# A change to a kernel

A Trainium2 kernel in Tile for eight cores. Each change is traced through the code before it is run; then its result is given, and at the end why.

## The inputs

From the reference program:

~~~python
D_MODEL = 1024
BATCH = 1
SEQ = 512
DEPTH = 1
EPS = 1e-6
CONV_CH = D_MODEL
CONV_K = 31
CONV_PAD = (CONV_K - 1) // 2
ATTN_HEADS = 8
ATTN_DH = 64
ATTN_QK = ATTN_HEADS * 2 * ATTN_DH
ATTN_V = ATTN_HEADS * 2 * ATTN_DH
Q_BLOCK = 128
SGU_WIDTH = D_MODEL
SGU_GROUPS = 8
SGU_GROUP_DIM = SGU_WIDTH // SGU_GROUPS
CHUNK = 128
N_BRANCH = 3
D_FF = 4 * D_MODEL
COL_SIZES = (CONV_CH, CONV_CH, ATTN_QK, ATTN_QK, ATTN_V, SGU_WIDTH, SGU_WIDTH, N_BRANCH * D_MODEL)
SPLITS = tuple(int(s) for s in np.cumsum(COL_SIZES)[:-1])
W_IN_COLS = int(sum(COL_SIZES))
kernel_name = "hybrid_conv_diffattn_sgu_encoder"
_first_inputs = setup_float32
_narrow_inputs = setup_float32
~~~

The reference program's inputs, by name, type and shape, before any split over the cores:

~~~text
x: bfloat16 [1, 512, 1024]
norm_mix_pre: bfloat16 [1, 1024]
norm_mix_post: bfloat16 [1, 1024]
w_in: bfloat16 [1, 1024, 10240]
b_gate: bfloat16 [1, 3072]
conv_w: bfloat16 [1, 31, 1024]
conv_b: bfloat16 [1, 1024]
conv_ln_g: bfloat16 [1, 1024]
conv_ln_b: bfloat16 [1, 1024]
lam_q1: bfloat16 [1, 64]
lam_k1: bfloat16 [1, 64]
lam_q2: bfloat16 [1, 64]
lam_k2: bfloat16 [1, 64]
subln_g: bfloat16 [1, 128]
sgu_ln_g: bfloat16 [1, 1024]
sgu_ln_b: bfloat16 [1, 1024]
sgu_w: bfloat16 [1, 8, 128, 128]
sgu_b: bfloat16 [1, 8, 128]
w_proj_conv: bfloat16 [1, 1024, 1024]
w_proj_attn: bfloat16 [1, 1024, 1024]
w_proj_sgu: bfloat16 [1, 1024, 1024]
w_out: bfloat16 [1, 1024, 1024]
norm_ffn_pre: bfloat16 [1, 1024]
norm_ffn_post: bfloat16 [1, 1024]
w_ffn_up: bfloat16 [1, 1024, 4096]
w_ffn_down: bfloat16 [1, 4096, 1024]
~~~

## The kernel

This version passes the check below.

~~~python
import math
import numpy as np
import ml_dtypes
import concourse.bass as bass
from concourse import mybir
BF = mybir.dt.bfloat16
F32 = mybir.dt.float32
I32 = mybir.dt.int32
ACT = mybir.ActivationFunctionType
ALU = mybir.AluOpType
AX = mybir.AxisListType
P = 128
D = 1024
T = 512
KT = 8
EPS = 1e-6
GROUPS = [list(range(8))]
ALL = ("core_a", "core_b", "hbm")
def input_shard_spec():
    return {
        "x": (None, ALL, None),
        "conv_w": (None, None, ALL),
        "conv_b": (None, ALL),
        "sgu_ln_g": (None, ALL),
        "sgu_ln_b": (None, ALL),
        "sgu_w": (None, ALL, None, None),
        "sgu_b": (None, ALL, None),
        "w_ffn_up": (None, None, ALL),
        "w_ffn_down": (None, ALL, None),
    }
def const_table():
    c = np.zeros((P, 576), np.float32)
    c[:, 0:128] = np.eye(128)
    for p in range(P):
        c[p, 128 + p // 4 * 4:132 + p // 4 * 4] = 1.0
        for q in range(4):
            c[p, 256 + 128 * (p % 16 // 8) + 32 * q + p % 8 * 4 + q] = 1.0
        c[p, 512 + p % 32] = 1.0
    for s in range(4):
        for kk in range(8):
            if 4 * kk + s < 31:
                c[4 * kk + s, 544 + 8 * s + kk] = 1.0
    return c.astype(ml_dtypes.bfloat16)
def kernel(tc, ins, outs):
    nc = tc.nc
    out = outs[0]
    pid_s = nc.sync.partition_id()
    pid_g = nc.gpsimd.partition_id()
    ctab = nc.inline_tensor(const_table(), name="ctab")
    slopes = np.array([8.0 * 2.0 ** -(h + 1) for h in range(8)], np.float32)
    stab = nc.inline_tensor(np.repeat(slopes[:, None], P, 1).copy(), name="stab")
    pool_cm = tc.sbuf_pool(name="sb", bufs=1)
    pool = pool_cm.__enter__()
    work_cm = tc.sbuf_pool(name="wk", bufs=2)
    work = work_cm.__enter__()
    ps_cm = tc.psum_pool(name="ps", bufs=8)
    psum = ps_cm.__enter__()
    ET = mybir.EngineType
    try:
        with tc.manual_schedule(engines={ET.PE, ET.Activation, ET.DVE, ET.SP}):
            body(tc, nc, ins, out, pid_s, pid_g, ctab, stab, pool, work, psum)
    finally:
        ps_cm.__exit__(None, None, None)
        work_cm.__exit__(None, None, None)
        pool_cm.__exit__(None, None, None)
def body(tc, nc, ins, out, pid_s, pid_g, ctab, stab, pool, work, psum):
    V, S, PE, G = nc.vector, nc.scalar, nc.tensor, nc.gpsimd
    def sb(shape, name, dt=BF, tag=None):
        return pool.tile(shape, dt, name=name, tag=tag or name)
    def wk(shape, tag, dt=BF):
        return work.tile(shape, dt, name=tag, tag=tag)
    def ps(shape=(P, 512), dt=F32):
        return psum.tile(list(shape), dt, name="b", tag="b")
    def exchange(dst, src, stream, **kw):
        with tc.collective(replica_groups=GROUPS, shared_outs=[dst], sems=1, stream=stream) as cc:
            inc = cc.remote_dma_broadcast_einops(dst, src, remote_sem=cc.sems[0], **kw)
            cc.wait_inc(cc.sems[0], inc, acquire=[dst])
    xo = sb([64, D], "xo")
    nc.sync.dma_start(out=xo[:], in_=ins["x"][0])
    cst = sb([P, 576], "cst")
    prow0 = sb([8, P], "prow0")
    prowB = sb([32, P], "prowB")
    prowA = sb([36, P], "prowA")
    slope = sb([P, 1], "slope", F32)
    ones = sb([P, 512], "ones")
    warm = sb([P, 1], "warm", F32)
    epsx = sb([P, 1], "epsx", F32)
    V.memset(epsx[:], EPS)
    V.memset(ones[:], 1.0)
    def rows(name):
        return ins[name][0].rearrange("(k p) -> k p", p=P)
    S.activation(out=warm[:], in_=epsx[:], func=ACT.Abs_reciprocal_sqrt)
    S.dma_start(out=cst[:, 0:128], in_=ctab[:, 0:128])
    S.dma_start(out=prow0[:], in_=rows("norm_mix_pre"))
    w_in = ins["w_in"][0].rearrange("(k p) (s c) -> p k s c", p=P, s=10)
    flow = []
    def after(d, other):
        tc.add_manual_dep(d.ins, other.ins.name,
                          mybir.DependencyInfo(mybir.DependencyClass.Sync, mybir.DependencyReason.DATA),
                          reason="short DMA queue")
    hold = []
    def bulk(out, in_, depth=4):
        d = nc.sync.dma_start(out=out, in_=in_)
        if hold:
            after(d, hold.pop())
        elif len(flow) >= depth:
            after(d, flow[-depth])
        flow.append(d)
    def load_win(name, slots, tag=None):
        t = sb([P, KT, len(slots), P], name, tag=tag)
        for j, s0 in enumerate(slots):
            for h in (slice(0, 4), slice(4, 8)):
                bulk(t[:, h, j, :], w_in[:, h, s0, bass.ds(pid_s * P, P)])
        return t
    w_qkv = load_win("w_qkv", (2, 3))
    ident = cst[:, 0:128]
    fold = cst[:, 128:256]
    def rsqrt(y, x, shape, n):
        t = wk(shape, n + "t", I32)
        yi = wk(shape, n + "y", I32)
        cur = yi[:].bitcast(F32)
        a = wk(shape, n + "a", F32)
        ops = [lambda: V.tensor_single_scalar(out=t[:], in_=x.bitcast(I32), scalar=1, op=ALU.logical_shift_right),
               lambda: V.tensor_scalar(out=yi[:], in0=t[:], scalar1=-1.0, scalar2=1597463007.0, op0=ALU.mult, op1=ALU.add)]
        for dst in (cur, y):
            ops += [lambda: V.tensor_tensor(out=a[:], in0=cur, in1=cur, op=ALU.mult),
                    lambda: V.scalar_tensor_tensor(out=a[:], in0=a[:], scalar=-0.5, in1=x, op0=ALU.mult, op1=ALU.mult),
                    lambda dst=dst: V.scalar_tensor_tensor(out=dst, in0=a[:], scalar=1.5, in1=cur, op0=ALU.add, op1=ALU.mult)]
        return ops
    def merge(*chains):
        chains = [list(c) for c in chains]
        while any(chains):
            for c in chains:
                if c:
                    c.pop(0)()
    dummy = ps()
    def spin(n):
        for k in range(n):
            PE.matmul(dummy[:], lhsT=ones[:, 0:128], rhs=ones[:], start=True, stop=True)
    spin(6)
    ssx = sb([64, 2], "ssx", F32)
    rx = sb([64, 1], "rx", F32)
    dgx = sb([64, 64], "dgx")
    pp0 = sb([P, 8], "pp0", F32)
    cuts = (0, 2, 4, 8)
    def pieces(t):
        v = t[:].rearrange("p a b f -> p (a b f)")
        return [v[:, 512 * c0:512 * c1].rearrange("p (r k f) -> p r k f", r=8, f=64) for c0, c1 in zip(cuts, cuts[1:])]
    j1 = wk([P, 512], "sm1")
    V.tensor_tensor_reduce(out=j1[0:64, :], in0=xo[:, 0:512], in1=xo[:, 0:512], scale=1.0, scalar=0.0,
                           op0=ALU.mult, op1=ALU.add, accum_out=ssx[:, 0:1])
    j0 = wk([P, 512], "sm0")
    S.activation(out=j0[0:64, :], in_=xo[:, 512:D], func=ACT.Square, accum_out=ssx[:, 1:2])
    V.tensor_tensor(out=ssx[:, 0:1], in0=ssx[:, 0:1], in1=ssx[:, 1:2], op=ALU.add)
    S.activation(out=rx[:], in_=ssx[:, 0:1], func=ACT.Abs_reciprocal_sqrt, scale=1.0 / D, bias=epsx[0:64, :])
    pp_ps = ps((P, 8), BF)
    PE.transpose(pp_ps[:, :], prow0[:], ident[0:8, 0:8])
    V.tensor_scalar(out=dgx[:], in0=ident[0:64, 0:64], scalar1=rx[:], scalar2=None, op0=ALU.mult)
    V.tensor_copy(out=pp0[:], in_=pp_ps[:])
    h_ps = ps((P, 8, 64))
    for k in range(KT):
        PE.matmul(h_ps[:, k, :], lhsT=xo[:, k * P:(k + 1) * P], rhs=dgx[:], start=True, stop=True)
    spin(5)
    hx = sb([P, 8, 64], "hx")
    hTb = sb([P, 8, 8, 64], "hT", tag="t8a")
    hT = pieces(hTb)
    for i in range(3):
        r = slice(cuts[i], cuts[i + 1])
        hold[:] = [V.tensor_tensor(out=hx[:, r, :], in0=h_ps[:, r, :],
                                   in1=pp0[:, r].unsqueeze(2).to_broadcast([P, cuts[i + 1] - cuts[i], 64]), op=ALU.mult)]
        exchange(hT[i].rearrange("p r k f -> p r (k f)"), hx[:, r, :].rearrange("p k f -> p (k f)"), f"h{i}",
                 repeat="R p f -> S p R f")
    last_hx = hold[0]
    def hk(k):
        i = 0 if k < 2 else 1 if k < 4 else 2
        return hT[i][:, :, k - cuts[i], :]
    def o8(acc):
        return acc[:].rearrange("p (r t) -> p r t", r=8)
    w_zab = load_win("w_zab", (1, 0), tag="t4a")
    w_sv = load_win("w_sv", (6,))
    w_v = load_win("w_v", (4,))
    w_su = load_win("w_su", (5,))
    w_g = sb([P, KT, 3, P], "w_g")
    for h in range(4):
        r = slice(2 * h, 2 * h + 2)
        bulk(w_g[:, r].rearrange("p k j c -> p k (j c)"),
             ins["w_in"][0].rearrange("(k p) n -> p k n", p=P)[:, r, bass.ds(pid_s * 384 + 7168, 384)])
    lamv = sb([P, 4, 64], "lamv")
    after(G.dma_start(out=prowA[0:31, :], in_=ins["conv_w"][0]), last_hx)
    G.dma_start(out=prowA[31:32, :], in_=ins["conv_b"][:, :])
    G.dma_start(out=prowA[32:33, :], in_=ins["subln_g"][:, :])
    for j, n in enumerate(("lam_q1", "lam_k1", "lam_q2", "lam_k2")):
        G.dma_start(out=lamv[:, j, :], in_=ins[n][0].partition_broadcast(P))
    G.dma_start(out=slope[:], in_=stab[bass.ds(pid_g, 1), :].rearrange("a p -> p a"))
    G.dma_start(out=prowA[33:36, :], in_=ins["b_gate"][0, bass.ds(pid_g * 384, 384)].rearrange("(k p) -> k p", p=P))
    dist = sb([P, 896], "dist", F32)
    G.iota(dist[:], pattern=[[-1, 896]], base=384, channel_multiplier=1, allow_small_or_imprecise_dtypes=True)
    G.dma_start(out=cst[:, 128:576], in_=ctab[:, 128:576])
    sgw = sb([P, P], "sgw")
    G.dma_start(out=sgw[:], in_=ins["sgu_w"][0, 0])
    sgg = sb([P, P], "sgg")
    sgb = sb([P, P], "sgb")
    G.dma_start(out=sgg[:], in_=ins["sgu_ln_g"][0].partition_broadcast(P))
    G.dma_start(out=sgb[:], in_=ins["sgu_ln_b"][0].partition_broadcast(P))
    sbrow = sb([1, P], "sbrow")
    G.dma_start(out=sbrow[:], in_=ins["sgu_b"][0])
    G.dma_start(out=prowB[0:8, :], in_=rows("conv_ln_g"))
    G.dma_start(out=prowB[8:16, :], in_=rows("conv_ln_b"))
    G.dma_start(out=prowB[16:24, :], in_=rows("norm_mix_post"))
    G.dma_start(out=prowB[24:32, :], in_=rows("norm_ffn_pre"))
    def load_w(name, src, kt, n, tag=None, depth=4):
        t = sb([P, kt, n], name, tag=tag)
        v = src.rearrange("(k p) c -> p k c", p=P)
        for c in range(0, n, 512):
            for h in range(0, kt, 2):
                bulk(t[:, h:h + 2, c:c + 512], v[:, h:h + 2, c:c + 512], depth)
        return t
    wp_b = load_w("wp_b", ins["w_proj_attn"][0], KT, D)
    wp_c = load_w("wp_c", ins["w_proj_sgu"][0], KT, D)
    wp_a = load_w("wp_a", ins["w_proj_conv"][0], KT, D)
    w_out = load_w("w_out", ins["w_out"][0], KT, D)
    gpo = sb([P, 256], "gpo")
    gsrc = ins["norm_ffn_post"][0]
    nc.sync.dma_start(out=gpo[:], in_=bass.AP(tensor=gsrc.tensor, offset=gsrc.offset, ap=[[0, 32], [256, 4], [1, 256]]))
    w_up = load_w("w_up", ins["w_ffn_up"][0], KT, 512, tag="t8e")
    def tok_mm(acc, i, k, rhs):
        for u in range(2):
            PE.matmul(acc[64 * u:64 * u + 64, i, :], lhsT=hk(k)[:, 2 * i + u, :], rhs=rhs,
                      start=(k == 0), stop=(k == KT - 1), tile_position=(0, 64 * u))
    def zT(w, j):
        acc = ps()
        for k in range(KT):
            PE.matmul(o8(acc), lhsT=w[:, k, j, :], rhs=hk(k), start=(k == 0), stop=(k == KT - 1))
        return acc
    def ztok(w, j):
        acc = ps((P, 4, P))
        for i in range(4):
            for k in range(KT):
                tok_mm(acc, i, k, w[:, k, j, :])
        return acc
    qT = sb([P, T], "qT")
    kTn = sb([P, T], "kTn")
    zq, zk = ps(), ps()
    for i in range(3):
        for acc, j in ((zq, 0), (zk, 1)):
            for k in range(cuts[i], cuts[i + 1]):
                PE.matmul(o8(acc), lhsT=w_qkv[:, k, j, :], rhs=hk(k), start=(k == 0), stop=(k == KT - 1))
    S.activation(out=dist[:], in_=dist[:], func=ACT.Abs, scale=slope[:])
    S.activation(out=warm[:], in_=epsx[:], func=ACT.Exp)
    V.tensor_copy(out=qT[:], in_=zq[:])
    S.activation(out=kTn[:], in_=zk[:], func=ACT.Copy, scale=-1.0)
    pex = [[None, None] for _ in range(4)]
    dg = sb([P, 4, 2, P], "dg")
    zs = sb([P, 4, 2], "zs", F32)
    mx = sb([P, 4, 2], "mx", F32)
    def scores(i):
        c = 384 - i * P
        for j in range(2):
            sps = ps()
            PE.matmul(sps[:], lhsT=qT[64 * j:64 * j + 64, i * P:(i + 1) * P], rhs=kTn[64 * j:64 * j + 64, :],
                      start=True, stop=True)
            sm = wk([P, T], f"sm{j}", F32)
            V.tensor_tensor_reduce(out=sm[:], in0=sps[:], in1=dist[:, c:c + T], scale=0.125, scalar=3.0e38,
                                   op0=ALU.add, op1=ALU.min, accum_out=mx[:, i, j:j + 1])
            stage(2)
            pj = sb([P, T], f"pex{i}{j}", tag=f"e{2*i+j}")
            S.activation(out=pj[:], in_=sm[:], func=ACT.Exp, scale=-1.0, bias=mx[:, i, j:j + 1],
                         accum_out=zs[:, i, j:j + 1])
            pex[i][j] = pj
    pp = sb([P, 36], "pp", F32)
    ppB = sb([P, 32], "ppB", F32)
    dcv = sb([P, 31, 32], "dcv")
    def stage(n):
        for _ in range(n):
            if lam_steps:
                lam_steps.pop(0)()
    zb = ps()
    def zb_part(k0, k1):
        for k in range(k0, k1):
            PE.matmul(o8(zb), lhsT=w_zab[:, k, 0, :], rhs=hk(k), start=(k == 0), stop=(k == KT - 1))
    lam_init = 0.8 - 0.6 * math.exp(-0.3 * 0)
    lprod = sb([P, 2, 64], "lprod", F32)
    lsum = sb([P, 2], "lsum", F32)
    lexp = sb([P, 2], "lexp", F32)
    lw = sb([P, 8], "lw", F32)
    lam, iL, nlam, thr, epsL = (lw[:, j:j + 1] for j in (0, 1, 2, 3, 4))
    V.tensor_tensor(out=lprod[:], in0=lamv[:, 0:4:2, :], in1=lamv[:, 1:4:2, :], op=ALU.mult)
    V.tensor_reduce(out=lsum[:], in_=lprod[:], axis=AX.X, op=ALU.add)
    S.activation(out=lexp[:], in_=lsum[:], func=ACT.Exp)
    lam_steps = [
        lambda: V.tensor_tensor(out=lam, in0=lexp[:, 0:1], in1=lexp[:, 1:2], op=ALU.subtract),
        lambda: V.tensor_scalar(out=lam, in0=lam, scalar1=lam_init, scalar2=None, op0=ALU.add),
        lambda: V.tensor_scalar(out=nlam, in0=lam, scalar1=-1.0, scalar2=None, op0=ALU.mult),
        lambda: V.tensor_tensor(out=iL, in0=lam, in1=nlam, op=ALU.max),
        lambda: V.tensor_scalar(out=iL, in0=iL, scalar1=1.0, scalar2=None, op0=ALU.max),
        lambda: V.reciprocal(out=iL, in_=iL),
        lambda: V.tensor_tensor(out=nlam, in0=nlam, in1=iL, op=ALU.mult),
        lambda: V.tensor_scalar(out=thr, in0=iL, scalar1=1.8446743e19, scalar2=None, op0=ALU.mult),
        lambda: V.tensor_tensor(out=thr, in0=thr, in1=thr, op=ALU.mult),
        lambda: V.tensor_scalar(out=epsL, in0=iL, scalar1=iL, scalar2=EPS, op0=ALU.mult, op1=ALU.mult),
        lambda: V.tensor_scalar(out=epsL, in0=epsL, scalar1=1e-30, scalar2=None, op0=ALU.max),
    ]
    za = ps()
    def za_part(k0, k1):
        for k in range(k0, k1):
            PE.matmul(o8(za), lhsT=w_zab[:, k, 1, :], rhs=hk(k), start=(k == 0), stop=(k == KT - 1))
    zb_part(0, 4)
    ppa_ps = ps((P, 36), BF)
    PE.transpose(ppa_ps[:, :], prowA[:], ident[0:36, 0:36])
    V.tensor_copy(out=pp[:], in_=ppa_ps[:])
    ppw = sb([P, 31], "ppw")
    V.tensor_scalar(out=ppw[:], in0=ppa_ps[:, 0:31], scalar1=0.5, scalar2=None, op0=ALU.mult)
    G.tensor_tensor(out=dcv[:], in0=cst[:, 512:544].unsqueeze(1).to_broadcast([P, 31, 32]),
                    in1=ppw[:].unsqueeze(2).to_broadcast([P, 31, 32]), op=ALU.mult)
    scores(0)
    zb_part(4, 8)
    scores(1)
    tzb = sb([P, T], "tzb", F32)
    S.activation(out=tzb[:], in_=zb[:], func=ACT.Tanh, scale=0.5)
    za_part(0, 4)
    scores(2)
    za_part(4, 8)
    ap_ = sb([P, 544], "apad")
    G.memset(ap_[:, 0:16], 0.0)
    G.memset(ap_[:, 528:544], 0.0)
    scores(3)
    V.scalar_tensor_tensor(out=ap_[:, 16:528], in0=tzb[:], scalar=1.0, in1=za[:], op0=ALU.add, op1=ALU.mult)
    stage(20)
    svz = ztok(w_sv, 0)
    S.activation(out=warm[:], in_=epsx[:], func=ACT.Gelu)
    cgs = [ps() for _ in range(4)]
    for j in range(31):
        for g in range(4):
            c = j % 4
            PE.matmul(cgs[g][32 * c:32 * c + 32, :], lhsT=dcv[32 * g:32 * g + 32, j, :],
                      rhs=ap_[32 * g:32 * g + 32, 1 + j:513 + j], start=(j < 4), stop=(j >= 27),
                      tile_position=(32 * g, 32 * c))
    csb = sb([P, 4, T], "csb", tag="csb")
    def vz_part(i0, i1):
        for i in range(i0, i1):
            for k in range(KT):
                tok_mm(vz, i, k, w_v[:, k, 0, :])
    vv = sb([P, 4, P], "vv")
    nb = sb([P, 8], "nb", F32)
    sso = sb([P, 4], "sso", F32)
    rz = sb([P, 4, 2], "rz", F32)
    def diag(i):
        t = slice(i, i + 2)
        V.reciprocal(out=rz[:, t, :], in_=zs[:, t, :])
        V.tensor_tensor(out=rz[:, t, :], in0=rz[:, t, :], in1=lw[:, 1:3].unsqueeze(1).to_broadcast([P, 2, 2]), op=ALU.mult)
        for ii in (i, i + 1):
            for j in range(2):
                V.tensor_scalar(out=dg[:, ii, j, :], in0=ident, scalar1=rz[:, ii, j:j + 1], scalar2=None, op0=ALU.mult)
    def attend_t(i):
        at = ps((P, 4, P))
        for k in range(4):
            for j in range(2):
                PE.matmul(at[:, k, :], lhsT=pex[i][j][:, k * P:(k + 1) * P], rhs=dg[:, i, j, :],
                          start=(j == 0), stop=(j == 1))
        ats = sb([P, 4, P], f"ats{i % 3}")
        V.tensor_copy(out=ats[:], in_=at[:])
        return ats
    def attend_o(i, ats):
        o_ps = o_box[0]
        for k in range(4):
            PE.matmul(o_ps[:, i, :], lhsT=ats[:, k, :], rhs=vv[:, k, :], start=(k == 0), stop=(k == 3))
    def osq(i):
        j2 = wk([P, P], "junko")
        S.activation(out=j2[:], in_=o_box[0][:, i, :], func=ACT.Square, accum_out=sso[:, i:i + 1])
    gsv = sb([P, 4, P], "gsv")
    sgst = sb([P, 4, 2], "sgst", F32)
    def sv_gelu(i):
        S.activation(out=gsv[:, i, :], in_=svz[:, i, :], func=ACT.Gelu, accum_out=sgst[:, i, 0:1])
    def sv_sq(i):
        j3 = wk([P, P], "junks")
        V.tensor_tensor_reduce(out=j3[:], in0=gsv[:, i, :], in1=gsv[:, i, :], scale=1.0, scalar=0.0,
                               op0=ALU.mult, op1=ALU.add, accum_out=sgst[:, i, 1:2])
    bgh = sb([P, 3], "bgh", F32)
    V.tensor_scalar(out=bgh[:], in0=pp[:, 33:36], scalar1=0.5, scalar2=None, op0=ALU.mult)
    gT = sb([P, 3, T], "gT")
    tgs = {}
    def gate(g):
        gz = zT(w_g, g)
        tgs[g] = wk([P, T], "tg")
        S.activation(out=tgs[g][:], in_=gz[:], func=ACT.Tanh, scale=0.5, bias=bgh[:, g:g + 1])
    def gate_out(g):
        V.tensor_scalar(out=gT[:, g, :], in0=tgs[g][:], scalar1=0.5, scalar2=0.5, op0=ALU.mult, op1=ALU.add)
    def gate_mm(gz, g, k0, k1):
        for k in range(k0, k1):
            PE.matmul(o8(gz), lhsT=w_g[:, k, g, :], rhs=hk(k), start=(k == 0), stop=(k == KT - 1))
    def gate_act(gz, g):
        tgs[g] = wk([P, T], "tg")
        S.activation(out=tgs[g][:], in_=gz[:], func=ACT.Tanh, scale=0.5, bias=bgh[:, g:g + 1])
    o_box = []
    diag(0)
    def su_mm(k0, k1):
        for k in range(k0, k1):
            PE.matmul(o8(suz), lhsT=w_su[:, k, 0, :], rhs=hk(k), start=(k == 0), stop=(k == KT - 1))
    for i in range(4):
        sv_gelu(i)
    diag(2)
    a0 = attend_t(0)
    a1 = attend_t(1)
    vz = ps((P, 4, P))
    vz_part(0, 4)
    V.tensor_copy(out=csb[:, 0, :], in_=cgs[0][:])
    for g in (1, 2, 3):
        S.activation(out=csb[:, g, :], in_=cgs[g][:], func=ACT.Copy)
    S.activation(out=vv[:], in_=vz[:], func=ACT.Copy)
    for i in range(4):
        j3 = wk([P, P], "junks")
        S.activation(out=j3[:], in_=gsv[:, i, :], func=ACT.Square, accum_out=sgst[:, i, 1:2])
    sgall = sb([P, 8, 8], "sgall", F32)
    exchange(sgall[:], sgst[:].rearrange("p a b -> p (a b)"), "sg", repeat="R p f -> S p R f")
    a2 = attend_t(2)
    suz = ps()
    su_mm(0, 3)
    o_ps = ps((P, 4, P))
    o_box.append(o_ps)
    attend_o(0, a0)
    attend_o(1, a1)
    a3 = attend_t(3)
    cps = ps()
    for g in range(4):
        PE.matmul(cps[32 * g:32 * g + 32, :], lhsT=cst[:, 512:544], rhs=csb[:, g, :], start=True, stop=True,
                  tile_position=(0, 32 * g))
    cT = sb([P, T], "cT")
    S.activation(out=cT[:], in_=cps[:], func=ACT.Identity, bias=pp[:, 31:32])
    cA = sb([P, 8, 64], "cA")
    exchange(cA[:], cT[:].rearrange("p (s f) -> p s f", s=8), "cA", rearrange="R p S f -> S p R f")
    attend_o(2, a2)
    su_mm(3, 6)
    attend_o(3, a3)
    for i in range(4):
        osq(i)
    su_mm(6, 8)
    gu = sb([P, T], "gu")
    S.activation(out=gu[:], in_=suz[:], func=ACT.Gelu)
    S.activation(out=warm[:], in_=epsx[:], func=ACT.Abs_reciprocal_sqrt)
    gz0 = ps()
    gate_mm(gz0, 0, 0, 5)
    csq = sb([P, 8, 64], "csq")
    cst_ps = ps((P, 2, 64))
    cmu = sb([P, 64], "cmu", F32)
    cmub = sb([P, 64], "cmub")
    lngh = sb([P, 16], "lngh", F32)
    cmu2 = sb([P, 64], "cmu2", F32)
    cvar = sb([P, 64], "cvar", F32)
    cx = sb([P, 8, 64], "cx")
    crs = sb([P, 64], "crs")
    def csum(u, src):
        for k in range(KT):
            PE.matmul(cst_ps[:, u, :], lhsT=ones[:, 0:128], rhs=src[:, k, :], start=(k == 0), stop=(k == KT - 1))
    rn = sb([P, 8], "rn", F32)
    ro = sb([P, 4], "ro", F32)
    sst = sb([P, 8], "sst", F32)
    ssv = sst[:].rearrange("p (a b) -> p a b", b=2)
    mu = sb([P, 4], "mu", F32)
    mu2 = sb([P, 4], "mu2", F32)
    merge(
        [lambda: V.tensor_reduce(out=sst[:], in_=sgall[:].rearrange("p r f -> p f r"), axis=AX.X, op=ALU.add),
         lambda: V.tensor_scalar(out=mu[:], in0=ssv[:, :, 0], scalar1=1.0 / D, scalar2=None, op0=ALU.mult),
         lambda: V.tensor_tensor(out=mu2[:], in0=mu[:], in1=mu[:], op=ALU.mult),
         lambda: V.scalar_tensor_tensor(out=nb[:, 4:8], in0=ssv[:, :, 1], scalar=1.0 / D, in1=mu2[:],
                                        op0=ALU.mult, op1=ALU.subtract),
         lambda: V.tensor_scalar(out=nb[:, 4:8], in0=nb[:, 4:8], scalar1=0.0, scalar2=EPS, op0=ALU.max, op1=ALU.add)],
        [lambda: V.tensor_scalar(out=nb[:, 0:4], in0=sso[:], scalar1=1.0 / P, scalar2=epsL, op0=ALU.mult, op1=ALU.add),
         lambda: V.tensor_scalar(out=sso[:], in0=sso[:], scalar1=thr, scalar2=None, op0=ALU.is_lt)])
    S.activation(out=rn[:], in_=nb[:], func=ACT.Abs_reciprocal_sqrt)
    V.tensor_tensor(out=csq[:], in0=cA[:], in1=cA[:], op=ALU.mult)
    gate_mm(gz0, 0, 5, 8)
    csum(0, cA)
    csum(1, csq)
    V.tensor_tensor(out=ro[:], in0=rn[:, 0:4], in1=sso[:], op=ALU.mult)
    on = sb([P, 4, P], "on")
    for i in range(4):
        S.activation(out=on[:, i, :], in_=o_ps[:, i, :], func=ACT.Copy, scale=ro[:, i:i + 1])
    ppb_ps = ps((P, 32), BF)
    PE.transpose(ppb_ps[:, :], prowB[:], ident[0:32, 0:32])
    wt_ps = ps((P, P), BF)
    PE.transpose(wt_ps[:], sgw[:], ident)
    wsT = sb([P, P], "wsT")
    gvn = sb([P, 4, P], "gvn")
    def gvn_step(i):
        V.tensor_scalar(out=gvn[:, i, :], in0=gsv[:, i, :], scalar1=mu[:, i:i + 1], scalar2=rn[:, 4 + i:5 + i],
                        op0=ALU.subtract, op1=ALU.mult)
    merge(
        [lambda i=i: gvn_step(i) for i in range(4)]
        + [lambda: V.tensor_tensor(out=gvn[:], in0=gvn[:], in1=sgg[:].unsqueeze(1).to_broadcast([P, 4, P]), op=ALU.mult),
           lambda: V.tensor_tensor(out=gvn[:], in0=gvn[:], in1=sgb[:].unsqueeze(1).to_broadcast([P, 4, P]), op=ALU.add)],
        [lambda: V.tensor_scalar(out=cmu[:], in0=cst_ps[:, 0, :], scalar1=1.0 / D, scalar2=None, op0=ALU.mult),
         lambda: V.tensor_tensor(out=cmu2[:], in0=cmu[:], in1=cmu[:], op=ALU.mult),
         lambda: V.scalar_tensor_tensor(out=cvar[:], in0=cst_ps[:, 1, :], scalar=1.0 / D, in1=cmu2[:],
                                        op0=ALU.mult, op1=ALU.subtract),
         lambda: V.tensor_scalar(out=cvar[:], in0=cvar[:], scalar1=0.0, scalar2=EPS, op0=ALU.max, op1=ALU.add),
         lambda: V.tensor_copy(out=cmub[:], in_=cmu[:])])
    S.activation(out=wsT[:], in_=wt_ps[:], func=ACT.Copy)
    S.activation(out=ppB[:], in_=ppb_ps[:], func=ACT.Copy)
    S.activation(out=crs[:], in_=cvar[:], func=ACT.Abs_reciprocal_sqrt)
    S.activation(out=warm[:], in_=epsx[:], func=ACT.Tanh)
    gate_act(gz0, 0)
    def bk(t, n=8):
        return t[:].unsqueeze(1).to_broadcast([P, n, 64])
    def bf(ap, n=8):
        return ap.unsqueeze(2).to_broadcast([P, n, 64])
    gz1 = ps()
    gate_mm(gz1, 1, 0, 8)
    ot_ps = ps((P, T), BF)
    for i in range(4):
        PE.transpose(ot_ps[:, i * P:(i + 1) * P], on[:, i, :], ident)
    oT = sb([P, T], "oT")
    oA = sb([P, 8, 64], "oA")
    V.tensor_scalar(out=oT[:], in0=ot_ps[:], scalar1=pp[:, 32:33], scalar2=1.0 - lam_init, op0=ALU.mult, op1=ALU.mult)
    exchange(oA[:], oT[:].rearrange("p (s f) -> p s f", s=8), "oA", rearrange="R p S f -> S p R f")
    gz2 = ps()
    gate_mm(gz2, 2, 0, 2)
    gate_act(gz1, 1)
    mps = ps((P, 4, P))
    for i in range(4):
        PE.matmul(mps[:, i, :], lhsT=ones[0:1, 0:128], rhs=sbrow[:], start=True, stop=False)
        PE.matmul(mps[:, i, :], lhsT=gvn[:, i, :], rhs=wsT[:], start=False, stop=True)
    gate_mm(gz2, 2, 2, 8)
    gate_out(0)
    for h in range(2):
        r = slice(4 * h, 4 * h + 4)
        V.tensor_tensor(out=cx[:, r, :], in0=cA[:, r, :], in1=bk(cmub, 4), op=ALU.subtract)
    gate_out(1)
    sT = sb([P, T], "sT")
    V.tensor_tensor(out=sT[:], in0=mps[:].rearrange("p a b -> p (a b)"), in1=gu[:], op=ALU.mult)
    sA = sb([P, 8, 64], "sA")
    exchange(sA[:], sT[:].rearrange("p (s f) -> p s f", s=8), "sA", rearrange="R p S f -> S p R f")
    V.tensor_scalar(out=lngh[:], in0=ppB[:, 0:16], scalar1=0.5, scalar2=None, op0=ALU.mult)
    for h in range(2):
        r = slice(4 * h, 4 * h + 4)
        V.tensor_tensor(out=cx[:, r, :], in0=cx[:, r, :], in1=bk(crs, 4), op=ALU.mult)
    gate_act(gz2, 2)
    gate_out(2)
    gA = sb([P, 8, 3, 64], "gA")
    gAn = gA[:].rearrange("p r g f -> p (r g) f")
    exchange(gA[:], gT[:].rearrange("p g (s f) -> p g s f", s=8), "gA", rearrange="R p g S f -> S p R g f")
    cth = sb([P, 8, 64], "cth")
    aA = sb([P, 8, 64], "aA")
    for h in range(2):
        r = slice(4 * h, 4 * h + 4)
        for k in range(4 * h, 4 * h + 4):
            if k % 3 == 2:
                S.activation(out=cx[:, k, :], in_=cx[:, k, :], func=ACT.Identity, scale=lngh[:, k:k + 1],
                             bias=lngh[:, 8 + k:9 + k])
            else:
                V.tensor_scalar(out=cx[:, k, :], in0=cx[:, k, :], scalar1=lngh[:, k:k + 1], scalar2=lngh[:, 8 + k:9 + k],
                                op0=ALU.mult, op1=ALU.add)
        S.activation(out=cth[:, r, :], in_=cx[:, r, :], func=ACT.Tanh)
    for h in range(2):
        r = slice(4 * h, 4 * h + 4)
        V.scalar_tensor_tensor(out=aA[:, r, :], in0=cth[:, r, :], scalar=1.0, in1=cx[:, r, :], op0=ALU.add, op1=ALU.mult)
    S.activation(out=warm[:], in_=epsx[:], func=ACT.Abs_reciprocal_sqrt)
    def proj(w, act):
        acc = ps((P, 8, 64))
        for m in range(8):
            for k in range(KT):
                PE.matmul(acc[:, m, :], lhsT=w[:, k, m * P:(m + 1) * P], rhs=act[:, k, :],
                          start=(k == 0), stop=(k == KT - 1))
        return acc
    yb = proj(wp_b, oA)
    tb = sb([P, 8, 64], "tb", tag="e4")
    V.tensor_tensor(out=tb[:], in0=yb[:], in1=gAn[:, 8:16, :], op=ALU.mult)
    yc = proj(wp_c, sA)
    tcc = sb([P, 8, 64], "tcc", tag="e5")
    V.tensor_tensor(out=tcc[:], in0=yc[:], in1=gAn[:, 16:24, :], op=ALU.mult)
    V.tensor_tensor(out=tb[:], in0=tb[:], in1=tcc[:], op=ALU.add)
    xoT = sb([P, 8, 64], "xoT", tag="e7")
    xo_ps = ps((P, 8, 64), BF)
    for k in range(KT):
        PE.transpose(xo_ps[:, k, :], xo[:, k * P:(k + 1) * P], ident[0:64, 0:64])
    S.activation(out=xoT[:], in_=xo_ps[:], func=ACT.Copy)
    ta = sb([P, 8, 64], "ta", tag="e3")
    mixin = sb([P, 8, 64], "mixin", tag="e2")
    for h in range(2):
        acc = ps((P, 4, 64))
        for m in range(4):
            for k in range(KT):
                PE.matmul(acc[:, m, :], lhsT=wp_a[:, k, (4 * h + m) * P:(4 * h + m + 1) * P], rhs=aA[:, k, :],
                          start=(k == 0), stop=(k == KT - 1))
        r = slice(4 * h, 4 * h + 4)
        V.tensor_tensor(out=ta[:, r, :], in0=acc[:], in1=gAn[:, r, :], op=ALU.mult)
        V.tensor_tensor(out=mixin[:, r, :], in0=tb[:, r, :], in1=ta[:, r, :], op=ALU.add)
    xog = sb([P, 8, 64], "xog", tag="pex_x")
    V.tensor_tensor(out=xog[:], in0=xo_ps[:], in1=bf(ppB[:, 24:32]), op=ALU.mult)
    foldf = sb([P, P], "foldf", F32)
    V.tensor_copy(out=foldf[:], in_=fold)
    st = sb([P, 3], "st", F32)
    V.memset(st[:], 0.0)
    gpp = sb([P, 8], "gpp", F32)
    V.tensor_tensor(out=gpp[:], in0=ppB[:, 16:24], in1=ppB[:, 24:32], op=ALU.mult)
    msq = sb([P, 8, 64], "msq", tag="e0")
    gm = sb([P, 8, 64], "gm", tag="e1")
    gmg = sb([P, 8, 64], "gmg")
    accs = [ps((P, 4, 64)), ps((P, 4, 64))]
    def wo(m0, m1, k0, k1):
        for mm in range(m0, m1):
            for k in range(k0, k1):
                PE.matmul(accs[mm // 4][:, mm % 4, :], lhsT=w_out[:, k, mm * P:(mm + 1) * P], rhs=mixin[:, k, :],
                          start=(k == 0 and mm % 4 == 0), stop=(k == KT - 1 and mm % 4 == 3))
    wo(0, 8, 0, 4)
    for h in range(2):
        wo(4 * h, 4 * h + 4, 4, 8)
        r = slice(4 * h, 4 * h + 4)
        S.activation(out=msq[:, r, :], in_=accs[h][:], func=ACT.Square)
        V.tensor_tensor(out=gmg[:, r, :], in0=accs[h][:], in1=bf(gpp[:, 4 * h:4 * h + 4], 4), op=ALU.mult)
    r_ps = ps((P, 64))
    for k in range(KT):
        PE.matmul(r_ps[:], lhsT=ones[:, 0:128], rhs=msq[:, k, :], start=(k == 0), stop=(k == KT - 1))
    dummy = ps()
    for k in range(11):
        PE.matmul(dummy[:], lhsT=ones[:, 0:128], rhs=ones[:], start=True, stop=True)
    rm = sb([P, 64], "rm", F32)
    S.activation(out=rm[:], in_=r_ps[:], func=ACT.Abs_reciprocal_sqrt, scale=1.0 / D, bias=epsx[:])
    x1 = sb([P, 2, 64, 4], "x1", tag="e6")
    x1g = sb([P, 8, 64], "x1g")
    hAb = sb([P, 8, 8, 64], "hA", tag="t8c")
    hA = pieces(hAb)
    for h in range(3):
        r = slice(cuts[h], cuts[h + 1])
        V.tensor_tensor(out=x1g[:, r, :], in0=gmg[:, r, :], in1=bk(rm, cuts[h + 1] - cuts[h]), op=ALU.mult)
        hold[:] = [V.tensor_tensor(out=x1g[:, r, :], in0=x1g[:, r, :], in1=xog[:, r, :], op=ALU.add)]
        exchange(hA[h].rearrange("p r k f -> p r (k f)"), x1g[:, r, :].rearrange("p k f -> p (k f)"), f"x{h}",
                 repeat="R p f -> S p R f")
    w_dn = load_w("w_dn", ins["w_ffn_down"][0], 4, D, tag="t8b")
    for h in range(2):
        r = slice(4 * h, 4 * h + 4)
        V.tensor_tensor(out=gm[:, r, :], in0=accs[h][:], in1=bf(ppB[:, 16 + 4 * h:20 + 4 * h], 4), op=ALU.mult)
    V.tensor_tensor(out=gm[:], in0=gm[:], in1=bk(rm), op=ALU.mult)
    V.tensor_tensor(out=x1[:].rearrange("p kk t q -> p q kk t"), in0=gm[:].rearrange("p (q kk) t -> p q kk t", kk=2),
                    in1=xoT[:].rearrange("p (q kk) t -> p q kk t", kk=2), op=ALU.add)
    fT = sb([P, 4, 4, 8, 16], "fT", tag="t4a")
    ups = [ps() for _ in range(4)]
    def up(f, h):
        for k in range(cuts[h], cuts[h + 1]):
            PE.matmul(ups[f][:].rearrange("p (r t) -> p r t", r=8), lhsT=w_up[:, k, f * P:(f + 1) * P],
                      rhs=hA[h][:, :, k - cuts[h], :], start=(k == 0), stop=(k == KT - 1))
    for h in range(2):
        for f in range(4):
            up(f, h)
    for f in range(4):
        up(f, 2)
        rl = wk([P, T], "rl")
        S.activation(out=rl[:], in_=ups[f][:], func=ACT.Relu)
        rv = rl[:].rearrange("p (s t i) -> p s t i", s=8, t=4)
        V.tensor_tensor(out=fT[:, f].rearrange("p t s i -> p s t i"), in0=rv, in1=rv, op=ALU.mult)
    np_ = (P, 64, 64)
    toks = (slice(0, 2), slice(2, 3), slice(3, 4))
    x1t = sb([P, 3, 256], "x1t", F32, tag="dist")
    x1_ps = ps((P, 3, 256), BF)
    for u in range(3):
        for kk in range(2):
            PE.transpose(x1_ps[0:np_[u], u, kk * P:(kk + 1) * P],
                         x1[:, kk, 16 * toks[u].start:16 * toks[u].stop, :].rearrange("p j q -> p (j q)"), ident)
    V.tensor_copy(out=x1t[:, 0, :], in_=x1_ps[:, 0, :])
    V.tensor_copy(out=x1t[0:64, 1:3, :], in_=x1_ps[0:64, 1:3, :])
    for u in range(3):
        j4 = wk([P, 256], "junk4")
        S.activation(out=j4[0:np_[u], :], in_=x1t[0:np_[u], u, :], func=ACT.Square, accum_out=st[0:np_[u], u:u + 1])
    partb = sb([P, 4, D], "part", tag="t8a")
    fAb = sb([P, 4, D], "fA", tag="t8e")
    rA0 = sb([P, 8, 256], "rA0", tag="t8d")
    rAb = sb([64, 2, 8, 256], "rAb", tag="t8c")
    rA = (rA0[:], rAb[:, 0], rAb[:, 1])
    veps = sb([P, 3], "veps", F32)
    accd = {}
    def mms(t, dh, f0, f1):
        if f0 == 0:
            accd[t, dh] = ps()
        for f in range(f0, f1):
            lhs = fT[:, f, t].rearrange("p s i -> p (s i)")
            PE.matmul(accd[t, dh][:], lhsT=lhs, rhs=w_dn[:, f, dh * 512:dh * 512 + 512], start=(f == 0), stop=(f == 3))
    def evac(t, dh):
        dst, src = partb[:, t, dh * 512:dh * 512 + 512], accd[t, dh]
        if t == 3 and dh == 1:
            S.activation(out=dst[:, 0:256], in_=src[:, 0:256], func=ACT.Copy)
            V.tensor_copy(out=dst[:, 256:512], in_=src[:, 256:512])
        elif dh == 0:
            S.activation(out=dst, in_=src[:], func=ACT.Copy)
        else:
            V.tensor_copy(out=dst, in_=src[:])
    def send(u):
        exchange(fAb[:, toks[u], :], partb[:, toks[u], :], f"f{u}", rearrange="R (S i) t f -> S (R i) t f")
    ovA = out[0].rearrange("(r a j) (q f) -> a (j q) r f", r=8, a=2, q=4)
    ovB = out[0].rearrange("(r a j) (q f) -> a (j q) r f", r=8, a=4, q=4)
    ov = (ovA[0], ovB[2], ovB[3])
    def final(u):
        n = np_[u]
        f_ps = ps((P, 256))
        for q in range(4):
            for c in range(n // 32):
                PE.matmul(f_ps[32 * c:32 * c + 32, :], lhsT=cst[:, 256 + 128 * (c % 2) + 32 * q:288 + 128 * (c % 2) + 32 * q],
                          rhs=fAb[:, toks[u].start + c // 2, q * 256:q * 256 + 256], start=(q == 0), stop=(q == 3),
                          tile_position=(0, 32 * c))
        fs = wk([P, 1], "fs", F32)
        j5 = wk([P, 256], "junk5")
        S.activation(out=j5[0:n, :], in_=f_ps[0:n, :], func=ACT.Square, accum_out=fs[0:n, :])
        tmp = wk([P, 256], "tmpf", F32)
        V.tensor_tensor(out=tmp[0:n, :], in0=f_ps[0:n, :], in1=gpo[0:n, :], op=ALU.mult)
        m_ps = ps((P, 1))
        PE.matmul(m_ps[0:n, :], lhsT=foldf[0:n, 0:n], rhs=fs[0:n, :], start=True, stop=True)
        fac = wk([P, 1], "fac", F32)
        S.activation(out=fac[0:n, :], in_=m_ps[0:n, :], func=ACT.Abs_reciprocal_sqrt, scale=1.0 / D, bias=veps[0:n, u:u + 1])
        res = sb([P, 256], f"res{u}")
        V.scalar_tensor_tensor(out=res[0:n, :], in0=tmp[0:n, :], scalar=fac[0:n, :], in1=x1t[0:n, u, :],
                               op0=ALU.mult, op1=ALU.add)
        exchange(rA[u], res[0:n, :], f"r{u}", repeat="R p f -> S p R f")
        nc.sync.dma_start(out=ov[u], in_=rA[u])
    for n in range(4):
        mms(n // 2, n % 2, 0, 3)
    for n in range(4):
        mms(n // 2, n % 2, 3, 4)
        evac(n // 2, n % 2)
    send(0)
    v_ps = ps((P, 3))
    PE.matmul(v_ps[:], lhsT=foldf[:], rhs=st[:], start=True, stop=True)
    V.tensor_scalar(out=veps[:], in0=v_ps[:], scalar1=1.0 / D, scalar2=EPS, op0=ALU.mult, op1=ALU.add)
    V.tensor_tensor(out=veps[:], in0=veps[:], in1=veps[:], op=ALU.mult)
    V.tensor_scalar(out=veps[:], in0=veps[:], scalar1=EPS, scalar2=None, op0=ALU.mult)
    for t in (2, 3):
        for dh in range(2):
            mms(t, dh, 0, 4)
            evac(t, dh)
        send(t - 1)
    for u in range(3):
        final(u)
~~~

## The check

Each version is built for the chip and then run in the instruction-level simulator with its race detector on. The run must end, and the outputs must be finite and agree with the reference within bounds. A version can fail by a data race, a semaphore race, a deadlock, NaN or inf, wrong values, a read of memory that it has not written, or a refusal by the build. The simulator fills memory that was never written with NaN and refuses most reads of bytes that still belong to an earlier tile. Tile gives a tile its slot at its first write; tiles of one tag take their slots in the order in which the code first writes them, while other ready work may be reordered; a deadlock over slots is found when the kernel is built.

## Change 1, to the kernel above

~~~diff
--- before.py
+++ after.py
@@ -113,6 +113,8 @@
                 bulk(t[:, h, j, :], w_in[:, h, s0, bass.ds(pid_s * P, P)])
         return t
     w_qkv = load_win("w_qkv", (2, 3))
+    dist = sb([P, 896], "dist", F32)
+    G.iota(dist[:], pattern=[[-1, 896]], base=384, channel_multiplier=1, allow_small_or_imprecise_dtypes=True)
     ident = cst[:, 0:128]
     fold = cst[:, 128:256]
     def rsqrt(y, x, shape, n):
@@ -185,29 +187,28 @@
         r = slice(2 * h, 2 * h + 2)
         bulk(w_g[:, r].rearrange("p k j c -> p k (j c)"),
              ins["w_in"][0].rearrange("(k p) n -> p k n", p=P)[:, r, bass.ds(pid_s * 384 + 7168, 384)])
+    def gload(out, in_):
+        after(G.dma_start(out=out, in_=in_), last_hx)
     lamv = sb([P, 4, 64], "lamv")
-    after(G.dma_start(out=prowA[0:31, :], in_=ins["conv_w"][0]), last_hx)
-    G.dma_start(out=prowA[31:32, :], in_=ins["conv_b"][:, :])
-    G.dma_start(out=prowA[32:33, :], in_=ins["subln_g"][:, :])
+    gload(out=prowA[0:31, :], in_=ins["conv_w"][0])
+    gload(out=prowA[31:32, :], in_=ins["conv_b"][:, :])
+    gload(out=prowA[32:33, :], in_=ins["subln_g"][:, :])
     for j, n in enumerate(("lam_q1", "lam_k1", "lam_q2", "lam_k2")):
-        G.dma_start(out=lamv[:, j, :], in_=ins[n][0].partition_broadcast(P))
-    G.dma_start(out=slope[:], in_=stab[bass.ds(pid_g, 1), :].rearrange("a p -> p a"))
-    G.dma_start(out=prowA[33:36, :], in_=ins["b_gate"][0, bass.ds(pid_g * 384, 384)].rearrange("(k p) -> k p", p=P))
-    dist = sb([P, 896], "dist", F32)
-    G.iota(dist[:], pattern=[[-1, 896]], base=384, channel_multiplier=1, allow_small_or_imprecise_dtypes=True)
-    G.dma_start(out=cst[:, 128:576], in_=ctab[:, 128:576])
+        gload(out=lamv[:, j, :], in_=ins[n][0].partition_broadcast(P))
+    gload(out=slope[:], in_=stab[bass.ds(pid_g, 1), :].rearrange("a p -> p a"))
+    gload(out=prowA[33:36, :], in_=ins["b_gate"][0, bass.ds(pid_g * 384, 384)].rearrange("(k p) -> k p", p=P))
     sgw = sb([P, P], "sgw")
-    G.dma_start(out=sgw[:], in_=ins["sgu_w"][0, 0])
+    gload(out=sgw[:], in_=ins["sgu_w"][0, 0])
     sgg = sb([P, P], "sgg")
     sgb = sb([P, P], "sgb")
-    G.dma_start(out=sgg[:], in_=ins["sgu_ln_g"][0].partition_broadcast(P))
-    G.dma_start(out=sgb[:], in_=ins["sgu_ln_b"][0].partition_broadcast(P))
+    gload(out=sgg[:], in_=ins["sgu_ln_g"][0].partition_broadcast(P))
+    gload(out=sgb[:], in_=ins["sgu_ln_b"][0].partition_broadcast(P))
     sbrow = sb([1, P], "sbrow")
-    G.dma_start(out=sbrow[:], in_=ins["sgu_b"][0])
-    G.dma_start(out=prowB[0:8, :], in_=rows("conv_ln_g"))
-    G.dma_start(out=prowB[8:16, :], in_=rows("conv_ln_b"))
-    G.dma_start(out=prowB[16:24, :], in_=rows("norm_mix_post"))
-    G.dma_start(out=prowB[24:32, :], in_=rows("norm_ffn_pre"))
+    gload(out=sbrow[:], in_=ins["sgu_b"][0])
+    gload(out=prowB[0:8, :], in_=rows("conv_ln_g"))
+    gload(out=prowB[8:16, :], in_=rows("conv_ln_b"))
+    gload(out=prowB[16:24, :], in_=rows("norm_mix_post"))
+    gload(out=prowB[24:32, :], in_=rows("norm_ffn_pre"))
     def load_w(name, src, kt, n, tag=None, depth=4):
         t = sb([P, kt, n], name, tag=tag)
         v = src.rearrange("(k p) c -> p k c", p=P)
~~~

### Trace

**Step 1. The hunks.**
- Hunk 1, after `w_qkv = load_win("w_qkv", (2, 3))`: adds `dist = sb([P, 896], "dist", F32)` and its `G.iota`. Buffer: pool tag "dist", 896 × 4 = 3584 bytes per partition.
- Hunk 2, small loads: adds `def gload(out, in_)`, which issues a Pool DMA and gives it a dependency on `last_hx`. It rewrites the loads into `prowA`, `lamv`, `slope`, `sgw`, `sgg`, `sgb`, `sbrow` and `prowB` through `gload`.
- Hunk 2 also deletes the old `dist` tile and iota.
- Hunk 2 also deletes `G.dma_start(out=cst[:, 128:576], in_=ctab[:, 128:576])`. Buffer: columns 128 to 575 of `cst`.

**Step 2. The moved iota.** Is `dist` complete before its first reader? The first reader is `S.activation(out=dist[:], in_=dist[:], func=ACT.Abs, scale=slope[:])`, after the q and k matmuls. The iota has the same pattern, base 384 and channel multiplier 1, and covers all 896 columns. It writes SBUF, which Pool can write. Tile tracks the write-then-read on `dist` and places the wait between Pool and ScalarE. The tile is allocated under the same tag with the same shape, so no space is added. The later user of the tag, `x1t = sb([P, 3, 256], "x1t", F32, tag="dist")`, is first written after all `scores` calls, so the order of first writes within the tag is still `dist`, then `x1t`. The name `dist` is bound before `scores` is called. Nothing wrong is left here.

**Step 3. The `gload` helper.** Are its names bound, and is the dependency legal? `after` is defined above `bulk`, and takes `d.ins` and `other.ins`. `last_hx = hold[0]` is set straight after the three-trip loop over `cuts`. At trip i = 2, `hold[:]` holds the multiply over `r = slice(4, 8)`; the exchange does not pop `hold`, and the first `bulk` of `w_zab` comes later, so `hold[0]` exists at that line. `hold.pop()` in `bulk` removes the list entry only; `last_hx` keeps the instruction. The calls use the keywords `out=` and `in_=`, which match the signature.

**Step 4. A cycle through the new edges?** Every `gload` waits on the last `hx` multiply. That multiply needs `h_ps` and `pp0`. `pp0` comes from `prow0` and `ident`, both loaded on ScalarE's queue by `S.dma_start`. `h_ps` comes from `xo`, loaded on SP, and from `dgx`, built from `rx` and `ident`. None of those needs a Pool load. The operands `prowA`, `lamv`, `slope`, `sgw`, `sgg`, `sgb`, `sbrow` and `prowB` are all read after the `hx` multiplies in program order: the earliest are `slope` at the Abs activation and `lamv` in `lprod`. The edges point from earlier to later work, and no cycle appears.

**Step 5. Are the rewritten loads complete?** `prowA` gets rows 0 to 30, 31, 32 and 33 to 35: 31 + 1 + 1 + 3 = 36, the whole tile read by `PE.transpose(ppa_ps[:, :], prowA[:], ident[0:36, 0:36])`. `prowB` gets 8 × 4 = 32 rows. `lamv` gets j = 0, 1, 2, 3, all four slices. `slope`, `sgw`, `sgg`, `sgb` and `sbrow` are each written whole. The DMAs write disjoint bytes, so completion order among them does not matter; the Trainium skill's page on DMA says that DMAs are not ordered by sharing a queue, and the readers here rely on Tile's waits per DMA.

**Step 6. The deleted `cst` load.** Who writes `cst[:, 128:576]` now? The tile is `cst = sb([P, 576], "cst")`. The surviving write is `S.dma_start(out=cst[:, 0:128], in_=ctab[:, 0:128])`, which covers columns 0 to 127. The diff's plus lines hold no DMA from `ctab`; the replacements go from `b_gate` straight to `sgw`. A scan of the remaining code for writes to `cst` finds none: `ident` and `fold` are views, and both are only read. So 448 of 576 columns, 896 bytes per partition, have no writer.

**Step 7. The readers of those columns, in order.**
- `G.tensor_tensor(out=dcv[:], in0=cst[:, 512:544].unsqueeze(1).to_broadcast([P, 31, 32]), in1=ppw[:]...)` reads columns 512 to 543, which should hold the tiled 32 × 32 identity used for the conv taps.
- The `cps` matmuls, g = 0 to 3, use `lhsT=cst[:, 512:544]`.
- `V.tensor_copy(out=foldf[:], in_=fold)` reads columns 128 to 255.
- `final(u)` reads `cst[:, 256 + 128 * (c % 2) + 32 * q:...]`, for u = 0, q = 3, c = 1 that is columns 480 to 511.

All four lie within 128 to 575. The `dcv` instruction is met first: its other operand `ppw` is ready once `ppa_ps` is transposed, and no wait can be created for `cst[:, 512:544]`, since no instruction writes it.

**Step 8. Can another mechanism fill the bytes?** Tag "cst" has one buffer in a pool with `bufs=1` and only one tile, so no earlier tile of the tag left data there. `cst` takes its slot at its first write, the `ident` load, so the tile exists; the remaining bytes are unwritten, and the simulator holds NaN there. The inline tensor `ctab` still contains the whole table in DRAM, but nothing moves columns 128 onward. Nothing closes this suspicion.

**Step 9. How it would show.** The read in `dcv` is of bytes never written. If it were let through, `dcv` would be NaN in every element, the conv matmuls would put NaN into `cgs`, then `csb`, `cT` and the output. So the same fault has two faces: the read itself, and NaN downstream. The read is the earlier event, and it does not depend on schedule.

**Step 10. Weighing.** The moved iota and the `gload` edges are sound by steps 2 to 5. The missing load of `cst[:, 128:576]` is certain on every schedule, and its first victim is the `dcv` product on Pool. Forecast: the run is stopped by a read of memory that was never written, with NaN on the way as the nearest alternative label.

Verdict before the run: it reads memory that it has not written, or goes out of bounds (chance of passing: 2 in 100).

### Result

The version read memory that it had not written, or went out of bounds.

~~~text
concourse.bass_interp.WorkerFailure: Worker process crashed during simulation: 1 (exit code 1), 2 (exit code 1), 3 (exit code 1), 4 (exit code 1), 5 (exit code 1), 6 (exit code 1), 7 (exit code 1), 8 (exit code 1)
Worker 1 raised RuntimeError: Attempt to read data for sbuf tensor cst_111 (id: 7) accessed memory that's uninitialized
(The other workers' errors are in this exception's `raised`, and on stderr.)
~~~

## Trying a fix

Step 6 of the trace found this fault. The message names `cst_111`, the tile `cst`, read while uninitialized: columns 128 to 575 lost their only writer when the `ctab` load was deleted. A repair must supply that load again; routed through `gload`, it keeps the change's ordering after `last_hx`.

~~~diff
--- before.py
+++ after.py
@@ -198,4 +198,5 @@
     gload(out=slope[:], in_=stab[bass.ds(pid_g, 1), :].rearrange("a p -> p a"))
     gload(out=prowA[33:36, :], in_=ins["b_gate"][0, bass.ds(pid_g * 384, 384)].rearrange("(k p) -> k p", p=P))
+    gload(out=cst[:, 128:576], in_=ctab[:, 128:576])
     sgw = sb([P, P], "sgw")
     gload(out=sgw[:], in_=ins["sgu_w"][0, 0])
~~~

The restored load fills the 448 missing columns before `dcv`, `foldf`, the `cps` matmuls and `final` read them, and Tile makes those readers wait. The new edge to `last_hx` closes no cycle, since the `hx` multiplies need only columns 0 to 127 of `cst`. No space is added. The remaining risk is a second fault in the moved iota or in the many added edges, hidden until now because the run stopped early; steps 2 to 5 make that unlikely. Chance of passing: 92 in 100.

The patched version passed the check.

The pass confirms that the missing load was the fault and that no second one stood behind it in the check; the patched version was not run on a chip. The patch cures the fault: columns 128 to 575 of `cst` have a writer again. The load now also has an edge of its own to `last_hx`, which it did not have before the change, in line with the other loads. A plain `G.dma_start` at the same place would supply the same bytes, but that was not tried.

## Why change 1 failed

A version can fail by a read of bytes that no instruction has written, and here the read is refused; the rule comes from the check. Before the change, the Pool load from `ctab` into the upper columns protected the readers: it stood ahead of them in program order, so Tile made them wait for it. Without it there was no write to wait for. A chip would be harmed too: the conv selector, fold matrix and final sum matrices would be whatever SBUF held, so the results would be wrong (not run).

The trace in hindsight. The forecast was right. Step 6 decided it by finding no writer for the upper columns of `cst`, and step 7 listed the readers. The counts in steps 1, 5, 6 and 7 hold when recounted.

Step 3 also holds: `last_hx = hold[0]` stands before the first `bulk` of `w_zab`, so the entry is still in `hold` when it is read.

The result settles which of step 9's two faces shows: the run stopped at the read, before any report of NaN. The patched version keeps the moved iota and the `gload` edges and passes, which agrees with steps 2 to 4, though neither part was tested alone.

To carry over. When a block of loads is rewritten through a helper, match every deleted load to its replacement by destination slice; a tile filled by two partial loads can lose one and still look written.
